# A change to a kernel

A Trainium2 kernel in raw Bass. Each change is traced through the code before it is run; then its result is given, and at the end why.

## The inputs

From the reference program:

~~~python
D_MODEL = 1024
BATCH = 1
SEQ = 256
DEPTH = 2
DEC_BATCH = 1
DEC_SEQ = 512
PAST_LEN = 128
GRID_W = 64
N_MEM = 256
BLOCK = 128
EPS = 1e-6
ROPE_THETA = 10000.0
NEG_INF = -1e30
A_HEADS = 8
A_KV_HEADS = 2
A_HEAD_DIM = 64
A_GROUP = A_HEADS // A_KV_HEADS
A_Q = A_HEADS * A_HEAD_DIM
A_KV = A_KV_HEADS * A_HEAD_DIM
B_HEADS = 8
B_Q_RANK = 384
B_KV_RANK = 256
B_NOPE = 64
B_ROPE = 32
B_V = 64
B_QK = B_NOPE + B_ROPE
C_HEADS = 8
C_KV_HEADS = 2
C_HEAD_DIM = 64
C_GROUP = C_HEADS // C_KV_HEADS
C_WINDOW = 128
C_Q = C_HEADS * C_HEAD_DIM
C_KV = C_KV_HEADS * C_HEAD_DIM
X_HEADS = 4
X_HEAD_DIM = 64
X_Q = X_HEADS * X_HEAD_DIM
N_BRANCH = 4
N_EXPERTS = 16
EC_FACTOR = 2
D_EXPERT = 1024
A_WIDTH = A_Q + 2 * A_KV
B_WIDTH = B_Q_RANK + B_KV_RANK + B_ROPE
C_WIDTH = C_Q + 2 * C_KV
X_WIDTH = X_Q
IN_A = 0
IN_B = IN_A + A_WIDTH
IN_C = IN_B + B_WIDTH
IN_X = IN_C + C_WIDTH
IN_G = IN_X + X_WIDTH
IN_WIDTH = IN_G + N_BRANCH * D_MODEL
BR_A = 0
BR_B = BR_A + A_Q
BR_X = BR_C + C_Q
~~~

The reference program's inputs, by name, type and shape:

~~~text
x_prompt: float32 [1, 256, 1024]
x_sample: float32 [1, 512, 1024]
mem_prompt: float32 [1, 256, 1024]
mem_sample: float32 [1, 256, 1024]
norm1_g: float32 [2, 1024]
w_in: float32 [2, 1024, 6560]
a_q_norm: float32 [2, 64]
a_k_norm: float32 [2, 64]
b_q_a_norm: float32 [2, 384]
b_w_q_b: float32 [2, 384, 768]
b_kv_a_norm: float32 [2, 256]
b_w_kv_b: float32 [2, 256, 1024]
b_q_norm: float32 [2, 96]
b_k_norm: float32 [2, 96]
c_q_norm: float32 [2, 64]
c_k_norm: float32 [2, 64]
c_sink: float32 [2, 8]
x_q_norm: float32 [2, 64]
x_k_norm: float32 [2, 64]
mem_norm_g: float32 [2, 1024]
w_mem_kv: float32 [2, 1024, 512]
w_branch: float32 [2, 1792, 1024]
w_out: float32 [2, 1024, 1024]
norm2_g: float32 [2, 1024]
w_router: float32 [2, 1024, 16]
w_gate_up: float32 [2, 16, 1024, 2048]
w_down: float32 [2, 16, 1024, 1024]
~~~

## The kernel

This version passes the check below. Parts that the changes do not touch are left out, as marked.

~~~python
from contextlib import ExitStack
import concourse.bass as bass
from concourse import mybir
F32 = mybir.dt.float32
F32R = mybir.dt.float32r
U32 = mybir.dt.uint32
ALU = mybir.AluOpType
ACT = mybir.ActivationFunctionType
AX = mybir.AxisListType
P = 128
DEPTH = 2
D = 1024
KD = D // P
SEQS = [(0, 2), (2, 4)]
NT = 6
NTOK = NT * P
MT = 4
# ... lines 18 to 21 left out
NE = 16
CAPS = [32, 64]
CAP = sum(CAPS)
# ... lines 25 to 40 left out
TILES = (2, 3, 4, 5, 0, 1)
# ... lines 42 to 44 left out
NSAMPLE = 4
# ... lines 46 to 48 left out
class Signal:
    def __init__(self, sem, n, unit=1, lead=LEAD):
        self.sem, self.n, self.unit, self.lead = sem, n, unit, lead
    def start(self, eng):
        if self.lead:
            eng.sem_inc(self.sem, self.lead * self.unit)
    def at(self, layer, k):
        return (layer * self.n + k + 1 + self.lead) * self.unit
# ... lines 57 to 102 left out
GPARTS = [(0, 256, 512), (0, 0, 256), (P, 256, 512), (P, 0, 256)]
# ... lines 104 to 113 left out
def gate_slots(name, chunk, chunks):
    per, front = PER[name], FRONT[name] if chunk == 0 else 0
    first, behind = FIRST[name] if chunk == 0 else 0, int(chunk == chunks - 1)
# ... lines 117 to 128 left out
FIRST = {"A": 1, "B": 1, "C": 2, "X": 1}
# ... lines 130 to 138 left out
def build(nc, x_in, mem_in, w, gains, tables, y_prompt, y_sample):
    ctx = ExitStack()
    with ctx:
        def sb(name, shape, dt=F32):
            return ctx.enter_context(nc.sbuf_tensor(name, shape, dt))
        signals = []
        def sig(name, n, unit=1, lead=LEAD):
            s = Signal(ctx.enter_context(nc.semaphore(name)), n, unit, lead)
            signals.append(s)
            return s
        def dma_sig(name, n):
            return sig(name, n, 16)
        x_acc = nc.dram_tensor("x_acc", [NTOK, D], F32)
        h_rows = nc.dram_tensor("h_rows", [NTOK, D], F32)
        o_rows = nc.dram_tensor("o_rows", [12 * P, NTOK], F32)
        g_cols = nc.dram_tensor("g_cols", [4 * D, NTOK], F32)
        fgs = sb("fgs", [P, 2, 512])
        wo_hi2b = nc.alloc_sbuf_tensor_at("wo_hi2b", [P, 2, 512], F32R, offset=nc.sbuf_base - 4096)
        mkv = sb("mkv", [P, MT, 2 * 4 * HD])
        ident = sb("ident", [P, P])
        ones = sb("ones", [P, P])
        eps_t = sb("eps_t", [P, 1])
        cosB = sb("cosB", [P, 2 * NT, ROPE])
        sinB = sb("sinB", [P, 2 * NT, ROPE])
        ndist = sb("ndist", [P, 7 * P])
        slopes = sb("slopes", [P, 8])
        sinks = sb("sinks", [P, 8])
        g_head = sb("g_head", [P, 6, HD])
        g_b = sb("g_b", [P, 2, BQK])
        g_bc = sb("g_bc", [P, QR + KVR])
        stat = sb("stat", [P, 64])
        stat_m = sb("stat_m", [P, 16])
        stat_c = sb("stat_c", [P, 84])
        row_ss = sb("row_ss", [P, MT + NT])
        row_rt = sb("row_rt", [P, MT + NT])
        nmax = sb("nmax", [P, 4])
        nraw = sb("nraw", [P, 4])
        psums = sb("psums", [P, 4])
        esink = sb("esink", [P, 4])
        prec = sb("prec", [P, 4])
        it_slope = sb("it_slope", [P, 4])
        it_sink = sb("it_sink", [P, 4])
        it_nsink = sb("it_nsink", [P, 4])
        wr = sb("wr", [P, KD, NE])
        lg = sb("lg", [P, NT, NE])
        rst = sb("rst", [P, NT, 4])
        val = sb("val", [NE, CAP])
        idu = sb("idu", [NE, CAP], U32)
        idf = sb("idf", [NE, CAP])
        valT = sb("valT", [CAP, NE])
# ... lines 189 to 194 stand in the diff
            def plan():
                at = [0]
                def take(name, shape, dt=F32):
# ... lines 198 to 207 left out
        rows_region = region("rows_region", 2 * KD * NTOK * 4)
# ... lines 209 to 230 left out
        hT_hi = take("hT_hi", [P, KD, NTOK], F32R)
        hT_lo = take("hT_lo", [P, KD, NTOK], F32R)
        take = rows_region()
        X2 = take("X2", [P, NT, D])
        g_n2 = take("g_n2", [P, D])
        H2 = take("H2", [P, 2, D])
        nscr2 = take("nscr2", [P, D])
        H2T = take("H2T", [P, KD, P])
        affT = take("affT", [NE, NTOK])
# ... lines 240 to 250 left out
        YS = take("YS", [CAP, D])
# ... lines 252 to 358 left out
        bank = [ctx.enter_context(nc.psum_tensor(f"bank{i}", [P, 512], F32)) for i in range(8)]
# ... lines 360 to 363 left out
                return (memT_hi if hi else memT_lo), slice(i * P, (i + 1) * P)
            return (hT_hi if hi else hT_lo), slice((i - MT) * P, (i - MT + 1) * P)
# ... lines 366 to 372 stand in the diff
        first_hi = ctx.enter_context(nc.semaphore("first_hi_made"))
        first_lo = ctx.enter_context(nc.semaphore("first_lo_made"))
# ... lines 375 to 381 stand in the diff
        g2_in = dma_sig("g2_in", 2)
        gn2_in = dma_sig("gn2_in", 1)
# ... lines 384 to 447 left out
        mt_hi = sig("mt_hi", KD)
        mt_lo = sig("mt_lo", KD)
# ... lines 450 to 452 left out
        x_in2 = dma_sig("x_in2", 1)
        out_mm = sig("out_mm", 12)
        out_ev = sig("out_ev", 12)
# ... lines 456 to 462 stand in the diff
        r2_ev = sig("r2_ev", 12)
        rl_mm = sig("rl_mm", 6)
        rl_max = sig("rl_max", 6)
        rl_exp = sig("rl_exp", 6)
        rl_aff = sig("rl_aff", 6)
        aff_t = sig("aff_t", 2)
        aff_ev = sig("aff_ev", 1)
# ... lines 470 to 476 left out
        xs_t = sig("xs_t", 2 * NE)
        xs_hi = sig("xs_hi", 2 * NE)
# ... lines 479 to 483 left out
        a_hi = sig("a_hi", 2 * NE)
        a_lo = sig("a_lo", 2 * NE)
# ... lines 486 to 491 stand in the diff
        zk = Z[:, 2, :, 0:2 * HD]
        k_twice = {"A": [Z[:, 3, :, h * P:(h + 1) * P] for h in range(2)], "C": [KC[h][:] for h in range(2)]}
# ... lines 494 to 509 left out
        def o_of(br, h, s):
            t0, nt = SEQS[s]
            r, c = slice(h % 2 * HD, (h % 2 + 1) * HD), slice(t0 * P, (t0 + nt) * P)
# ... lines 513 to 515 left out
        def o_bank(h, s, rows):
            return bank[5][rows, 0:SEQS[s][1] * P]
# ... lines 518 to 524 left out
                return v_parts(br)[:, t, h, :]
            return VL2[:, t, :]
        def kpn(ap):
# ... lines 528 to 533 stand in the diff
        block = ctx.enter_context(nc.Block())
        @block.sync
        def _(sp):
            def load_w(l, j, src, width, rows=KD):
# ... lines 538 to 552 left out
            def store_gate(l, g, i):
                row, t0, n = GPARTS[i]
                row += g * CW
                sp.wait_ge(fg_ev.sem, fg_ev.at(l, 4 * g + i))
                sp.dma_start(g_cols[row:row + P, t0:t0 + n], fgs[:, i % 2, 0:n]).then_inc(fg_out[i % 2].sem, 16)
            def load_memory(t0, n, done):
                sp.dma_start(xin[:, t0:t0 + n, :], mem_in[t0 * P:(t0 + n) * P, :].rearrange("(t p) n -> p t n", p=P))\
# ... lines 560 to 567 left out
            for l in range(DEPTH):
                def load_gain(t, name, done):
                    sp.dma_start(t, gains[name][bass.ds(l, 1), :].to_broadcast([P, t.shape[-1]]))\
# ... lines 571 to 600 left out
                sp.dma_start(sinks[:], gains["c_sink"][bass.ds(l, 1), :].to_broadcast([P, 8])).then_inc(g2_in.sem, 16)
# ... lines 602 to 650 left out
                sp.sem_inc(passed["sp"], 1)
# ... lines 652 to 659 left out
                def load_gates(p):
                    sp.dma_start(G[:, p % 2], g_cols[:, :].rearrange("(b q p) n -> p b q n", p=P, q=KD)
# ... lines 662 to 676 left out
                for i in range(2):
                    sp.wait_ge(fg_out[i].sem, fg_out[i].at(l, 2 * NGATE - 1))
                    sp.sem_inc(passed["sp"], 1)
                load_gates(0)
# ... lines 681 to 688 stand in the diff
                        load_branch(p + 2)
                    if p == 1:
                        load_o(2)
# ... lines 692 to 697 left out
                sp.dma_start(g_n2[:], gains["norm2_g"][bass.ds(l, 1), :].to_broadcast([P, D])).then_inc(gn2_in.sem, 16)
                def load_pair_m(ex, i):
                    r, c = i % 2 * 512, i // 2 * DE
                    sp.dma_start(mraw[:, i], kpn(w["w_gate_up"][bass.ds(ex, 1), r:r + 512, c:c + DE]))\
                      .then_inc(m_in_pair[i].sem, 16)
                def load_down(ex, i):
                    r, c = i // 2 * 512, i % 2 * 512
                    sp.dma_start(m_raw(8 + i), kpn(w["w_down"][bass.ds(ex, 1), r:r + 512, c:c + 512]))\
# ... lines 706 to 713 left out
                            load_down(ex, pos - 8)
                for i, t in enumerate(TILES):
                    if i == NT - 1:
# ... lines 717 to 724 stand in the diff
                for i in range(4):
# ... lines 726 to 735 stand in the diff
            pool.memset(ones[:], 1.0)
            pool.memset(eps_t[:], EPS)
            pool.drain()
# ... lines 739 to 745 stand in the diff
                nu = len(br.units)
                for u, (h, s, t, last) in enumerate(br.units):
                    pool.wait_ge(p_rec.sem, p_rec.at(l, br.unit0 + it * nu + u))
                    pool.sem_inc(passed["pool"], 1)
                    n = br.window(u)[1] * P
                    pool.tensor_scalar(PR[:, u % 3, 0:n], PR[:, u % 3, 0:n], prec[:, u % 4:u % 4 + 1], 1.0,
                                       ALU.mult, ALU.mult).then_inc(p_norm.sem, 1)
            for l in range(DEPTH):
# ... lines 754 to 757 left out
                for i in [*range(16), 16, 18, 20, 22]:
                    c = i % 8
                    pool.wait_ge(br_ev.sem, br_ev.at(l, 17 + 2 * i))
                    pool.tensor_tensor(mT[:, c, :], mT[:, c, :], gp[:, i % 2, :], ALU.add).then_inc(acc_made.sem, 1)
                def gather(e, col):
                    pool.tensor_copy(ig[:], idxT[:, bass.ds(col, 1)]).then_inc(ig_ok.sem, 1)
                    pool.wait_ge(ig_ok.sem, ig_ok.at(l, e - 1))
# ... lines 765 to 775 stand in the diff
                    .then_inc(xs_in.sem, 16)
                pool.tensor_copy(isc[:], idxT[:, 0:1]).then_inc(first_sent.sem, 1)
                def expert(e, first, last):
                    if not last:
                        col = 1 if first else pool.snap(e + 1)
                        pool.wait_ge(xs_t.sem, xs_t.at(l, 2 * e + 1))
                        pool.sem_inc(passed["pool"], 1)
# ... lines 783 to 799 stand in the diff
                    expert(e, False, False)
                expert(NE - 1, False, True)
        @block.scalar
        def _(act):
            def hi_gemm(l, slot, k, used, last_use):
                act.wait_ge(w_in_slot[slot].sem, w_in_slot[slot].at(l, k))
                act.wait_ge(used.sem, used.at(l, last_use))
                act.activation(whi[:, slot, :], wraw[:, slot, :], ACT.Copy).then_inc(hi_made.sem, 1)
            def hi_quarter(l, i, slot, k, used, last_use, part):
                if i == 0:
                    act.wait_ge(w_in_slot[slot].sem, w_in_slot[slot].at(l, k))
                    act.sem_inc(passed["act"], 1)
                    act.wait_ge(used.sem, used.at(l, last_use))
                c = slice(i * 512, (i + 1) * 512)
                act.activation(whi[:, slot, c], wraw[:, slot, c], ACT.Copy).then_inc(hi_part.sem, 1)
            def gate_copy(l, g, i):
# ... lines 816 to 818 left out
                act.activation(fgs[:, i % 2, 0:n], gate_banks[i % 2][:, 0:n], ACT.Copy).then_inc(fg_ev.sem, 1)
            def hi_moe(l, e, pos):
# ... lines 821 to 823 left out
                act.activation(m_hi(pos), m_raw(pos), ACT.Copy).then_inc(hi_made.sem, 1)
            def row_squares(l, n):
                act.wait_ge(xin_in[n].sem, xin_in[n].at(l, 0))
                act.sem_inc(passed["act"], 1)
# ... lines 828 to 831 left out
            def row_roots(l, n):
                i = slice(2 * n, 2 * n + 2)
                act.activation(row_rt[:, i], row_ss[:, i], ACT.Sqrt, bias=eps_t[:, 0:1], scale=1.0 / D).then_inc(row_root.sem, 1)
            def mem_copy(l, g):
                c = g // MT
                act.wait_ge(mem_mm.sem, mem_mm.at(l, g))
                act.activation(mkv[:, g % MT, c * CW:(c + 1) * CW], bank[4 + (g + 2) % 4][:, 0:CW], ACT.Copy)\
                   .then_inc(mem_ev.sem, 1)
            def row_high(l, i):
                act.wait_ge(row_turned.sem, row_turned.at(l, i))
                to, c = row_turned_to(i, True)
                for h in range(2):
                    ins = act.activation(to[:, 4 * h:4 * h + 4, c],
                                         row_bank(i, h)[:].rearrange("p (k n) -> p k n", k=4), ACT.Copy)
                ins.then_inc(row_hi.sem, 1)
            def z_copy(l, j, t):
# ... lines 848 to 850 left out
                if j < 5:
                    act.activation(Z[:, j - 2, t, :], b[:, 0:256], ACT.Copy).then_inc(z_ev.sem, 1)
                elif j < 7:
                    act.activation(ZB[:, t, (j - 5) * 256:(j - 4) * 256], b[:, 0:256], ACT.Copy).then_inc(z_ev.sem, 1)
                else:
                    act.activation(ZB[:, t, 512:640], b[:, 0:128], ACT.Copy)
                    act.activation(krope[:, t, :], b[:, 128:160], ACT.Copy).then_inc(z_ev.sem, 1)
# ... lines 858 to 895 left out
            def out_half(l, br, it, u):
# ... lines 897 to 901 left out
                act.activation(o_of(br, h, s), o_bank(h, s, slice(HD, P)), ACT.Copy).then_inc(o_half.sem, 1)
            def v_high(l, br, it):
                act.activation(v_parts(br)[:][..., 0:HD], v_raw(br, it), ACT.Copy).then_inc(v_hi.sem, 1)
            def o_high(l, b, k):
                if b < 3:
                    act.wait_ge(o_in[b].sem, o_in[b].at(l, 0))
                    act.sem_inc(passed["act"], 1)
                raw, hi, _ = o_parts(b)
                act.activation(hi[:, k, :], raw[:, k, :], ACT.Copy).then_inc(oc_hi.sem, 1)
            def merge_high(l, u):
                if u in (13, 15, 17, 19):
                    i = (u - 13) // 2
                    if i == 0:
                        act.wait_ge(mw_in[0].sem, mw_in[0].at(l, 0))
                        act.sem_inc(passed["act"], 1)
                        act.wait_ge(fg_mm.sem, fg_mm.at(l, 4 * 14 + 3))
                    raw, hi, _ = m_weight(0)
                    act.activation(hi[:, i, :], raw[:, i, :], ACT.Copy).then_inc(mw_hi.sem, 1)
                if u in (14, 16, 18, 20):
                    o_high(l, 0, (u - 14) // 2)
            def attend(l, br, it, halves):
# ... lines 923 to 948 left out
                for u, (h, s, t, last) in enumerate(br.units):
# ... lines 950 to 954 left out
                    t0, _ = SEQS[s]
# ... lines 956 to 982 left out
            def turned_ac(l, br, it):
                k0 = it * br.nprep + br.prep0
                prep_copies(l, k0, [(K2[:, 0, c:c + n], P, n) for c, n in ((0, 512), (512, 256))])
                for i in range(2, 6):
# ... lines 987 to 989 left out
                    act.activation(Q4[0:HD, 2 * j, c:c + n], b[0:HD, 0:n], ACT.Copy)
                    act.activation(Q4[HD:P, 2 * j + 1, c:c + n], b[HD:P, 0:n], ACT.Copy).then_inc(prep_ev.sem, 1)
# ... lines 992 to 996 left out
            for l in range(DEPTH):
                if l == 0:
                    def first_rows(i, loaded, value, done):
# ... lines 1000 to 1002 left out
                        act.activation(row_rt[:, i:i + 1], row_ss[:, i:i + 1], ACT.Sqrt, bias=eps_t[:, 0:1],
                                       scale=1.0 / D).then_inc(done, 1)
                    def first_high(h, loaded, value, done):
                        act.wait_ge(loaded, value)
                        c = slice(h * SLOT // 2, (h + 1) * SLOT // 2)
# ... lines 1008 to 1015 stand in the diff
                    row_high(l, 1)
                row_high(l, 2)
                row_high(l, 3)
# ... lines 1019 to 1028 left out
                row_high(l, MT)
                mem_copy(l, 6)
                row_high(l, MT + 1)
                mem_copy(l, 7)
                z_high(l, 3)
                for t in range(NT):
                    z_copy(l, 2, t)
                    if t + 2 < NT:
                        row_high(l, MT + t + 2)
# ... lines 1038 to 1060 left out
                for i2 in range(br.its // 2):
                    for sub in range(2):
# ... lines 1063 to 1077 left out
                        for t in range(NT):
                            act.wait_ge(z_mm.sem, z_mm.at(l, it * NT + (ZX * NT + t)))
                            act.sem_inc(passed["act"], 1)
# ... lines 1081 to 1099 left out
                def weight_high(w, used):
                    act.wait_ge(mw_in[w % 2].sem, mw_in[w % 2].at(l, w // 2))
                    act.sem_inc(passed["act"], 1)
                    act.wait_ge(used.sem, used.at(l, 4 * 15 + 3 if w == 1 else 8 * (w - 2) + 7))
                    raw, hi, _ = m_weight(w)
                    act.activation(hi, raw, ACT.Copy).then_inc(mw_hi.sem, 1)
                def out_high(q):
                    act.wait_ge(wo_in[q].sem, wo_in[q].at(l, 0))
                    act.sem_inc(passed["act"], 1)
# ... lines 1109 to 1116 left out
                def merged_high(c):
# ... lines 1118 to 1121 left out
                    act.sem_inc(passed["act"], 1)
                    act.activation(mT_hi[:, c, :], mT[:, c, :], ACT.Copy).then_inc(mt_hi.sem, 1)
# ... lines 1124 to 1145 left out
                for c in range(4, KD):
                    merged_high(c)
                def mean_square(i):
                    act.wait_ge(out_ev.sem, out_ev.at(l, 2 * i + 1))
                    act.activation(nscr2[:], X2[:, TILES[i], :], ACT.Square, accum_out=row_ss[:, i % 2:i % 2 + 1])
                    act.drain()
                    act.activation(row_rt[:, i % 2:i % 2 + 1], row_ss[:, i % 2:i % 2 + 1], ACT.Sqrt, bias=eps_t[:, 0:1],
                                   scale=1.0 / D).then_inc(r2_root.sem, 1)
                def turned_high(t, h):
                    act.wait_ge(rl_mm.sem, rl_mm.at(l, t - 1))
                    act.wait_ge(r2_turn.sem, r2_turn.at(l, 2 * t + h))
                    act.activation(H2T[:, 4 * h:4 * h + 4, :], bank[4 + h][:].rearrange("p (k n) -> p k n", k=4),
                                   ACT.Copy).then_inc(r2_ev.sem, 1)
                mean_square(0)
                for t in range(NT):
# ... lines 1161 to 1163 left out
                    turned_high(t, 1)
                    if t == NT - 1:
                        act.preload_act_table(ACT.Exp)
# ... lines 1167 to 1181 stand in the diff
                    act.wait_ge(turned.sem, turned.at(l, k))
                    act.activation(dst, bank[b][:, 0:4 * CAP].rearrange("p (k n) -> p k n", k=4), ACT.Copy)\
                       .then_inc(done.sem, 1)
                for h in range(2):
                    part_copies(l, xs_t, h, 7 - h, xsT_hi[:, 4 * h:4 * h + 4, :], xs_hi)
                def next_mem(pos):
                    if pos in (7, 8):
                        row_squares(l + 1, pos - 7)
# ... lines 1190 to 1194 left out
                    if pos == 10:
                        row_high(l + 1, 0)
                        row_high(l + 1, 1)
                def expert(e, last):
                    for pos in range(MPOS):
# ... lines 1200 to 1203 left out
                        if pos in (1, 5):
# ... lines 1205 to 1207 left out
                            act.activation(sg[:, i, :], bank[2 * i][0:CAP, :], ACT.Silu).then_inc(silu_ok.sem, 1)
# ... lines 1209 to 1214 left out
                        if pos in (10, 11):
# ... lines 1216 to 1218 left out
                            act.sem_inc(passed["act"], 1)
                            act.wait_ge(m_used.sem, m_used.at(l, MPOS * e + pos))
                            act.sem_inc(passed["act"], 1)
                            gate = valT[:, bass.ds(ex, 1)] if not last else valT[:, ex:ex + 1]
                            act.activation(YS[:, i * 512:(i + 1) * 512], bank[4 + i][0:CAP, :], ACT.Copy, scale=gate)\
                               .then_inc(y_ev.sem, 1)
                        if last and l + 1 < DEPTH:
# ... lines 1226 to 1231 left out
        def _(dve):
# ... lines 1233 to 1250 left out
            def row_low(l, i):
                dve.wait_ge(row_hi.sem, row_hi.at(l, i))
                (lo, c), (hi, _) = row_turned_to(i, False), row_turned_to(i, True)
                for h in range(2):
                    ins = dve.tensor_tensor(lo[:, 4 * h:4 * h + 4, c],
                                            row_bank(i, h)[:].rearrange("p (k n) -> p k n", k=4),
                                            hi[:, 4 * h:4 * h + 4, c], ALU.subtract)
                ins.then_inc(row_lo.sem, 1)
# ... lines 1259 to 1412 left out
            def attend(l, br, it, quarters):
# ... lines 1414 to 1423 left out
                def biased(u):
# ... lines 1425 to 1430 left out
                    dve.scalar_tensor_tensor(out=PR[:, u % 3, 0:n], in0=ndist[:, o:o + n], scalar=it_slope[:, h:h + 1],
                                             in1=score_banks[u % 3][:, 0:n], op0=ALU.mult, op1=ALU.add).then_inc(c_bias.sem, 1)
# ... lines 1433 to 1445 left out
                def outputs(u):
# ... lines 1447 to 1450 left out
                    dve.tensor_tensor(out, o_bank(h, s, slice(0, HD)), out, ALU.add).then_inc(o_ev.sem, 1)
# ... lines 1452 to 1472 left out
                for u, (h, s, t, last) in enumerate(br.units):
                    dve.wait_ge(p_exp.sem, p_exp.at(l, u0 + u))
                    m = slice(u % 4, u % 4 + 1)
                    if br.name == "C":
                        dve.tensor_tensor(psums[:, m], psums[:, m], esink[:, m], ALU.add).then_inc(c_sum.sem, 1)
# ... lines 1478 to 1513 left out
            for l in range(DEPTH):
                if l == 0:
                    def first_norm(i, made, value):
                        dve.wait_ge(made, value)
                        dve.reciprocal(row_rt[:, i:i + 1], row_rt[:, i:i + 1])
# ... lines 1519 to 1522 left out
                        c = slice(h * SLOT // 2, (h + 1) * SLOT // 2)
                        dve.tensor_tensor(wlo[:, 0, c], wraw[:, 0, c], whi[:, 0, c], ALU.subtract).then_inc(done, 1)
# ... lines 1525 to 1532 stand in the diff
                    dve.drain()
                    row_norm(l, 2)
                    row_low(l, 1)
                    row_norm(l, 3)
                for i in range(2 if l == 0 else 0, MT):
                    row_low(l, i)
# ... lines 1539 to 1542 left out
                row_low(l, MT)
                row_norms(l, 4)
                row_low(l, MT + 1)
                lo_gemm(l, 3, 1)
                for i in range(MT + 2, MT + NT):
                    row_low(l, i)
# ... lines 1549 to 1551 left out
                for i in (0, 2, 4):
                    dve.tensor_scalar(g_head[:, i, :], g_head[:, i, :], HD ** -0.5, None, ALU.mult)
                dve.tensor_scalar(g_b[:, 0, :], g_b[:, 0, :], BQK ** -0.5, None, ALU.mult)
                dve.drain()
                for i in (2, 4):
                    dve.tensor_tensor(g_head[:, i + 1, :], g_head[:, i, :], g_head[:, i + 1, :], ALU.mult)
# ... lines 1558 to 1612 left out
                for p in range(MSTEPS):
                    for i in range(4):
# ... lines 1615 to 1617 left out
                        for h, (t0, n) in enumerate(((256, 512), (0, 256))):
# ... lines 1619 to 1625 left out
                            dve.tensor_tensor(out, G[:, p % 2, i, t0:t0 + n], bank[q % 8][:, 0:n], ALU.mult).then_inc(br_ev.sem, 1)
                        if own:
                            dve.wait_ge(br_ev.sem, br_ev.at(l, 8 * p + 2 * i + 1))
                            dve.tensor_tensor(mT[:, c, :], mT[:, c, :], gp[:, 1, :], ALU.add).then_inc(acc_own.sem, 1)
# ... lines 1630 to 1646 left out
                def residual(g):
                    i, c = g // 2, g % 2
                    cols = slice(c * 512, (c + 1) * 512)
                    dve.wait_ge(out_mm.sem, out_mm.at(l, OUT_AT[g]))
                    x = X2[:, TILES[i], cols]
                    dve.tensor_tensor(x, x, bank[g % 4][:], ALU.add).then_inc(out_ev.sem, 1)
                    if i >= 2:
                        dve.wait_ge(h_out[i % 2].sem, h_out[i % 2].at(l, i // 2 - 1))
                    dve.wait_ge(out_ev.sem, out_ev.at(l, g))
                    dve.tensor_tensor(H2[:, i % 2, cols], x, g_n2[:, cols], ALU.mult).then_inc(xg_made.sem, 1)
                def inverse_root(i):
                    dve.wait_ge(r2_root.sem, r2_root.at(l, i))
                    dve.reciprocal(row_rt[:, i % 2:i % 2 + 1], row_rt[:, i % 2:i % 2 + 1]).then_inc(r2_inv.sem, 1)
                def affinity(i):
                    dve.wait_ge(rl_mm.sem, rl_mm.at(l, i))
                    dve.tensor_reduce(rst[:, i, 0:1], bank[6][:, 0:NE], AX.X, ALU.max, negate=True)
                    dve.drain()
                    dve.wait_ge(r2_inv.sem, r2_inv.at(l, i))
                    dve.tensor_tensor(rst[:, i, 3:4], rst[:, i, 0:1], row_rt[:, i % 2:i % 2 + 1], ALU.mult).then_inc(rl_max.sem, 1)
                    dve.wait_ge(rl_exp.sem, rl_exp.at(l, i))
                    dve.reciprocal(rst[:, i, 2:3], rst[:, i, 1:2])
                    dve.drain()
                    dve.tensor_scalar(lg[:, i, :], lg[:, i, :], rst[:, i, 2:3], None, ALU.mult).then_inc(rl_aff.sem, 1)
                def affinities_in(s):
                    t0, n = SEQS[s]
                    dve.wait_ge(aff_t.sem, aff_t.at(l, 1 - s))
                    dve.tensor_copy(affT[:, t0 * P:(t0 + n) * P], bank[6 + s][0:NE, 512 - n * P:512])
                    dve.drain()
                def best8(s, r):
                    t0, n = SEQS[s]
                    a = affT[:, t0 * P:(t0 + n) * P]
                    c = s * CAPS[0] + 8 * r
                    v = val[:, c:c + 8]
                    dve.max(v, a)
                    dve.drain()
                    dve.max_index(idu[:, c:c + 8], v, a)
                    if r + 1 < CAPS[s] // 8:
                        dve.match_replace(a, v, a, -1.0)
                    dve.drain()
                dve.wait_ge(x_in2.sem, x_in2.at(l, 0))
                dve.wait_ge(gn2_in.sem, gn2_in.at(l, 0))
                for i in range(NT):
                    if i == 2:
# ... lines 1690 to 1715 stand in the diff
                dve.wait_ge(top_t.sem, top_t.at(l, 0))
# ... lines 1717 to 1722 stand in the diff
                       .then_inc(done.sem, 1)
                dve.wait_ge(first_sent.sem, first_sent.at(l, 0))
                lo_moe(l, 0, 0)
# ... lines 1726 to 1730 left out
                def expert(e, last):
                    for pos in range(MPOS):
# ... lines 1733 to 1737 left out
                        if pos in (3, 7):
# ... lines 1739 to 1741 left out
                            dve.tensor_tensor(act_s[:, i * 512:(i + 1) * 512], sg[:, i, :], bank[2 * i + 1][0:CAP, :],
                                              ALU.mult).then_inc(act_ok.sem, 1)
# ... lines 1744 to 1749 left out
                        if last and l + 1 < DEPTH and pos in (8, 9):
                            row_norms(l + 1, pos - 8)
                        if last and l + 1 < DEPTH and pos == 10:
# ... lines 1753 to 1757 left out
        def _(pe):
            def product3(out, lhs_hi, lhs_lo, rhs_hi, rhs_lo, first, last):
                pe.matmul(out, lhs_hi, rhs_hi, start=first, stop=False)
# ... lines 1761 to 1794 left out
            def gate_part(l, g, i, m, j):
                c, t0, n = GPARTS[i]
# ... lines 1797 to 1885 left out
            for l in range(DEPTH):
                if l == 0:
                    row_turn(l, 0)
                for c in range(2):
                    if l or c:
                        pe.wait_ge(lo_made.sem, lo_made.at(l, c))
                    for m in range(MT):
                        g = c * MT + m
                        if l == 0 and g == 0:
# ... lines 1895 to 1899 left out
                            group3(bank[6][:, 0:CW], 0, 0, CW, memT_hi, memT_lo, range(KD // 2, KD)).then_inc(mem_mm.sem, 1)
# ... lines 1901 to 1927 left out
                pe.sem_inc(passed["pe"], 1)
# ... lines 1929 to 1961 left out
                for p in range(MSTEPS):
# ... lines 1963 to 1968 left out
                    for i in range(4):
                        c = slice((i if b < 3 else 4 * (p % 2) + i) * P, (i + 1 if b < 3 else 4 * (p % 2) + i + 1) * P)
                        for h, (t0, n) in enumerate(((256, 512), (0, 256))):
                            q = 8 * p + 2 * i + h
                            pe.wait_ge(br_ev.sem, br_ev.at(l, q - 8))
                            if q == 5:
                                pe.wait_ge(o_ev.sem, o_ev.at(l, 55))
                                pe.sem_inc(passed["pe"], 1)
                            if q == 6:
                                pe.wait_ge(fg_ev.sem, fg_ev.at(l, 4 * NGATE - 1))
                                pe.sem_inc(passed["pe"], 1)
# ... lines 1980 to 1983 left out
                def project(g, k0, k1):
                    i, c = g // 2, g % 2
                    if k0 == 0:
                        if i < 2:
                            pe.wait_ge(wo_lo_made.sem, wo_lo_made.at(l, 2 * c + 1))
                        pe.wait_ge(out_ev.sem, out_ev.at(l, g - 4))
                        pe.wait_ge(br_ev.sem, br_ev.at(l, 56 + g if g < 4 else 63))
                    t = slice(TILES[i] * P, (TILES[i] + 1) * P)
                    for k in range(k0, k1):
                        if g in (0, 2):
                            pe.wait_ge(mt_lo.sem, mt_lo.at(l, k))
                        ins = product3(bank[g % 4][:], mT_hi[:, k, t], mT_lo[:, k, t], wo_hi(2 * c + k // 4, k % 4),
                                       wo_lo(2 * c + k // 4)[:, k % 4, :], k == 0, k == KD - 1)
                    if k1 == KD:
                        ins.then_inc(out_mm.sem, 1)
                def turn_h(i, halves=(0, 1)):
                    for h in halves:
                        pe.wait_ge(xg_made.sem, xg_made.at(l, 2 * i + h))
                        pe.wait_ge(r2_ev.sem, r2_ev.at(l, 2 * (i - 1) + h))
                        for k in range(4):
                            kk = 4 * h + k
                            ins = pe.transpose(bank[4 + h][:, k * P:(k + 1) * P], H2[:, i % 2, kk * P:(kk + 1) * P], ident[:])
                        ins.then_inc(r2_turn.sem, 1)
                def route(i, halves=(0, 1)):
                    pe.wait_ge(rl_exp.sem, rl_exp.at(l, i - 1))
                    for h in halves:
                        pe.wait_ge(r2_ev.sem, r2_ev.at(l, 2 * i + h))
                        for k in range(4 * h, 4 * h + 4):
                            ins = pe.matmul(bank[6][:, 0:NE], H2T[:, k, :], wr[:, k, :], start=k == 0, stop=k == KD - 1)
                    if 1 in halves:
                        ins.then_inc(rl_mm.sem, 1)
                def turn_affinities(s):
                    i0, n = (NSAMPLE, NT - NSAMPLE) if s == 0 else (0, NSAMPLE)
                    pe.wait_ge(rl_aff.sem, rl_aff.at(l, i0 + n - 1))
                    pe.sem_inc(passed["pe"], 1)
                    for i in range(n):
                        c = 512 - (n - i) * P
                        ins = pe.transpose(bank[6 + s][0:NE, c:c + P], lg[:, i0 + i, :], ident[:])
                    ins.then_inc(aff_t.sem, 1)
                pe.wait_ge(g2_in.sem, g2_in.at(l, 1))
                for k0 in (0, 4):
                    for g in (0, 2):
                        project(g, k0, k0 + 4)
                project(1, 0, KD)
                project(3, 0, 4)
                turn_h(0)
                project(3, 4, KD)
                for i in range(2, NT):
# ... lines 2032 to 2037 stand in the diff
                    route(i - 1)
# ... lines 2039 to 2046 stand in the diff
                turn_affinities(0)
                pe.wait_ge(top_done.sem, top_done.at(l, 0))
# ... lines 2049 to 2054 stand in the diff
                        ins = pe.transpose(bank[b][:, k * CAP:(k + 1) * CAP], src[:, kk * P:(kk + 1) * P], ident[0:CAP, 0:CAP])
                    ins.then_inc(done.sem, 1)
                def turn_xs(e, h):
# ... lines 2058 to 2063 left out
                def expert(e, last):
                    pe.wait_ge(xs_lo.sem, xs_lo.at(l, 2 * e + 1))
                    for pos in range(MPOS):
                        pe.wait_ge(lo_made.sem, lo_made.at(l, m_lo_index(e, pos)))
                        wh, wl = m_hi(pos), m_lo(pos)
                        if pos < 8:
                            if pos % 4 == 0:
                                pe.wait_ge(act_ok.sem, act_ok.at(l, 2 * e + (pos // 4 - 2)))
                            out, hi, lo, half = bank[pos // 2][0:CAP, :], xsT_hi, xsT_lo, pos % 2
                        else:
# ... lines 2074 to 2078 left out
                            out, hi, lo = bank[4 + i][0:CAP, :], aT_hi, aT_lo
# ... lines 2080 to 2091 left out
                        if last and l + 1 < DEPTH and pos == 10:
# ... lines 2093 to 2121 left out
def kernel(**inputs):
# ... lines 2123 to 2128 left out
    def give(name, a):
        a = _np.ascontiguousarray(a)
        arrays[f"in_{name}_dram"] = a
        return nc.dram_tensor(f"in_{name}_dram", a.shape, _mybir.dt.from_np(a.dtype), kind="ExternalInput").ap()
# ... lines 2133 to 2144 left out
~~~

## The check

Each version is built for the chip and then run in the instruction-level simulator with its race detector on. The run must end, and the outputs must be finite and agree with the reference within bounds. A version can fail by a data race, a semaphore race, a deadlock, NaN or inf, wrong values, a read of memory that it has not written, or a refusal by the build. The simulator fills memory that was never written with NaN and refuses most reads of bytes that still belong to an earlier tile. The race detector takes semaphore waits and drains, with what follows from them, as order. Queue order serves between TensorE's matmuls and transposes, except in the row-tile case below; on another engine it does not order a compute instruction's write after an earlier compute instruction's read, whatever the distance. It also counts as data races, when nothing orders them, two engines on one PSUM bank and 32-partition quadrant, reads included; two matmuls from different row tiles of one tiling mode into one bank and quadrant; and two Pool instructions in which different Q7 cores both read or both write the same 16 partitions, the cores being counted from each operand's start partition. A wait on an engine's compute instruction covers its earlier compute instructions. Most reads of SBUF or PSUM bytes last written under another tensor's name are refused, padding included.

## Change 1, to the kernel above

~~~diff
--- before.py
+++ after.py
@@ -189,6 +189,8 @@
         idxT = sb("idxT", [CAP, NE], U32)
         ig = sb("ig", [CAP, 1], U32)
         isc = sb("isc", [CAP, 1], U32)
+        idxO = sb("idxO", [CAPS[1], NE], U32)
+        iso = sb("iso", [CAPS[1], 1], U32)
         def region(name, size):
             slab = sb(name, [P, size // 4])
             start = nc.sbuf_base - size
@@ -366,7 +368,6 @@
         prep_banks = [bank[i] for i in (0, 1, 2)]
         score_banks = [bank[i] for i in (0, 1, 2)]
         gate_banks = [bank[i] for i in (6, 7)]
-        s_x0 = ctx.enter_context(nc.semaphore("x0_stored"))
         first_row = ctx.enter_context(nc.semaphore("first_row_loaded"))
         first_root = ctx.enter_context(nc.semaphore("first_root_made"))
         first_w = ctx.enter_context(nc.semaphore("first_weights_loaded"))
@@ -375,7 +376,6 @@
         s_tab = ctx.enter_context(nc.semaphore("tables_loaded"))
         s_cst = ctx.enter_context(nc.semaphore("consts_made"))
         passed = {e: ctx.enter_context(nc.semaphore(f"passed_{e}")) for e in ("act", "pool", "pe", "dve", "sp")}
-        s_out = ctx.enter_context(nc.semaphore("outputs_stored"))
         row_gain_in = [dma_sig(f"row_gain_in{i}", 1) for i in range(2)]
         gains_in = dma_sig("gains_in", 10)
         krope_in = sig("krope_in", 4)
@@ -456,7 +456,8 @@
         r2_root = sig("r2_root", 6)
         xg_made = sig("xg_made", 12)
         r2_inv = sig("r2_inv", 6)
-        r2_normed = sig("r2_normed", 6)
+        r2_normed = sig("r2_normed", 5)
+        h_last = sig("h_last", 1)
         x_out = dma_sig("x_out", 6)
         h_out = [dma_sig(f"h_out{i}", 3) for i in range(2)]
         r2_turn = sig("r2_turn", 12)
@@ -486,6 +487,10 @@
         y_ev = sig("y_ev", 2 * NE)
         y_out = sig("y_out", NE, 16, 0)
         y_done = sig("y_done", NE)
+        yo_out = ctx.enter_context(nc.semaphore("sample_rows_added"))
+        out_turned = ctx.enter_context(nc.semaphore("out_index_turned"))
+        out_index = ctx.enter_context(nc.semaphore("out_index_made"))
+        iso_ok = ctx.enter_context(nc.semaphore("iso_copied"))
         def m_lo_index(e, pos):
             return NGEMM + e * MPOS + pos
         zq = Z[:, 0:2, :, :].rearrange("p c t n -> p (c t) n")
@@ -528,6 +533,11 @@
             return ap.rearrange("o (k p) n -> (o p) k n", p=P)
         def lay(t, l):
             return t[bass.ds(l, 1)]
+        def x_rows(l, t):
+            if l + 1 < DEPTH:
+                return x_acc[t * P:(t + 1) * P, :]
+            t0 = SEQS[1][0]
+            return y_prompt[t * P:(t + 1) * P, :] if t < t0 else y_sample[(t - t0) * P:(t - t0 + 1) * P, :]
         def start_signals(eng, n):
             for s in signals[n::5]:
                 s.start(eng)
@@ -681,8 +691,7 @@
                 load_gates(1)
                 load_out(0)
                 load_out(1)
-                sp.wait_ge(s_x0, 16)
-                sp.dma_start(X2[:], x_acc[:, :].rearrange("(t p) n -> p t n", p=P)).then_inc(x_in2.sem, 16)
+                sp.dma_start(X2[:], (x_acc if l else x_in)[:, :].rearrange("(t p) n -> p t n", p=P)).then_inc(x_in2.sem, 16)
                 for p in range(6):
                     sp.wait_ge(br_mm.sem, br_mm.at(l, 8 * p + 7))
                     if p + 2 < MWEIGHTS:
@@ -717,8 +726,9 @@
                         sp.wait_ge(out_mm.sem, out_mm.at(l, 11))
                         for n in range(3):
                             load_pair_m(l * NE, n)
+                        continue
                     sp.wait_ge(r2_normed.sem, r2_normed.at(l, i))
-                    sp.dma_start(x_acc[t * P:(t + 1) * P, :], X2[:, t, :]).then_inc(x_out.sem, 16)
+                    sp.dma_start(x_rows(l, t), X2[:, t, :]).then_inc(x_out.sem, 16)
                     sp.dma_start(h_rows[t * P:(t + 1) * P, :], H2[:, i % 2, :]).then_inc(h_out[i % 2].sem, 16)
                 sp.wait_ge(xs_in.sem, xs_in.at(l, 0))
                 load_pair_m(l * NE, 3)
@@ -726,10 +736,8 @@
                     load_down(l * NE, i)
                 with sp.Fori(0, NE - 1) as e:
                     m_loads(e)
+            sp.wait_ge(x_out.sem, x_out.at(DEPTH - 1, 5))
             sp.wait_ge(y_done.sem, y_done.at(DEPTH - 1, NE - 1))
-            sp.dma_start(y_prompt, x_acc[0:2 * P, :]).then_inc(s_out, 16)
-            sp.dma_start(y_sample, x_acc[2 * P:NTOK, :]).then_inc(s_out, 16)
-            sp.wait_ge(s_out, 32)
         @block.gpsimd
         def _(pool):
             start_signals(pool, 0)
@@ -739,7 +747,6 @@
             pool.affine_select(out=ident[:], in_=ones[:], compare_op=ALU.is_equal, fill=0.0, base=0,
                                pattern=[[-1, P]], channel_multiplier=1).then_inc(s_cst, 1)
             pool.wait_ge(xin_in[4].sem, (LEAD + 1) * 16)
-            pool.dma_start(x_acc[:, :], x_in).then_inc(s_x0, 16)
             for t, src in ((cosB, "cosB"), (sinB, "sinB"), (ndist, "ndist"), (slopes, "slopes")):
                 pool.dma_start(t[:], tables[src]).then_inc(s_tab, 16)
             def norm_p(l, br, it):
@@ -765,11 +772,15 @@
                     pool.sem_inc(passed["pool"], 1)
                     pool.indirect_dma_start(XS[:], None, h_rows[:, :], bass.IndirectOffsetOnAxis(ap=ig[:], axis=0))\
                         .then_inc(xs_in.sem, 16)
+                pool.wait_ge(r2_turn.sem, r2_turn.at(l, 2 * NT - 1))
+                pool.sem_inc(passed["pool"], 1)
+                pool.wait_ge(r2_inv.sem, r2_inv.at(l, NT - 1))
+                pool.sem_inc(passed["pool"], 1)
+                i = (NT - 1) % 2
+                pool.tensor_scalar(H2[:, i, :], H2[:, i, :], row_rt[:, i:i + 1], 1.0, ALU.mult, ALU.mult).then_inc(h_last.sem, 1)
                 for i in range(2):
                     pool.wait_ge(h_out[i].sem, h_out[i].at(l, 2))
                     pool.sem_inc(passed["pool"], 1)
-                pool.wait_ge(x_out.sem, x_out.at(l, 5))
-                pool.sem_inc(passed["pool"], 1)
                 pool.wait_ge(top_ev.sem, top_ev.at(l, 0))
                 pool.sem_inc(passed["pool"], 1)
                 pool.indirect_dma_start(XS[:], None, h_rows[:, :], bass.IndirectOffsetOnAxis(ap=idxT[:, 0:1], axis=0))\
@@ -783,17 +794,37 @@
                         gather(e + 1, col)
                     if not first:
                         pool.wait_ge(y_out.sem, y_out.at(l, e - 1))
+                        if l + 1 == DEPTH:
+                            pool.wait_ge(yo_out, e * 16)
                         pool.sem_inc(y_done.sem, 1)
                     col = e if first or last else pool.snap(e)
                     pool.tensor_copy(isc[:], idxT[:, bass.ds(col, 1)]).then_inc(isc_ok.sem, 1)
                     pool.wait_ge(isc_ok.sem, isc_ok.at(l, e))
                     pool.sem_inc(passed["pool"], 1)
+                    if l + 1 == DEPTH:
+                        if first:
+                            pool.wait_ge(out_index, 1)
+                        pool.tensor_copy(iso[:], idxO[:, bass.ds(col, 1)]).then_inc(iso_ok, 1)
+                        pool.wait_ge(iso_ok, e + 1)
+                        pool.sem_inc(passed["pool"], 1)
+                    if first:
+                        pool.wait_ge(x_out.sem, x_out.at(l, 5))
+                        pool.sem_inc(passed["pool"], 1)
                     pool.wait_ge(y_ev.sem, y_ev.at(l, 2 * e + 1))
                     pool.sem_inc(passed["pool"], 1)
-                    pool.indirect_dma_start(x_acc[:, :], bass.IndirectOffsetOnAxis(ap=isc[:], axis=0), YS[:], None,
-                                            compute_op=ALU.add).then_inc(y_out.sem, 16)
+                    if l + 1 < DEPTH:
+                        pool.indirect_dma_start(x_acc[:, :], bass.IndirectOffsetOnAxis(ap=isc[:], axis=0), YS[:], None,
+                                                compute_op=ALU.add).then_inc(y_out.sem, 16)
+                    else:
+                        n = CAPS[0]
+                        pool.indirect_dma_start(y_prompt, bass.IndirectOffsetOnAxis(ap=isc[0:n, :], axis=0), YS[0:n, :], None,
+                                                compute_op=ALU.add).then_inc(y_out.sem, 16)
+                        pool.indirect_dma_start(y_sample, bass.IndirectOffsetOnAxis(ap=iso[:], axis=0), YS[n:CAP, :], None,
+                                                compute_op=ALU.add).then_inc(yo_out, 16)
                     if last:
                         pool.wait_ge(y_out.sem, y_out.at(l, e))
+                        if l + 1 == DEPTH:
+                            pool.wait_ge(yo_out, (e + 1) * 16)
                         pool.sem_inc(y_done.sem, 1)
                 expert(0, True, False)
                 with pool.Fori(1, NE - 1) as e:
@@ -1008,8 +1039,8 @@
                         act.activation(whi[:, 0, c], wraw[:, 0, c], ACT.Copy).then_inc(done, 1)
                     first_rows(0, first_row, 16, first_root)
                     first_high(0, first_w, 16, first_hi)
+                    row_high(l, 0)
                     first_high(1, w_in_slot[0].sem, w_in_slot[0].at(l, 0), hi_made.sem)
-                    row_high(l, 0)
                     first_rows(1, xin_in[0].sem, xin_in[0].at(l, 0), row_root.sem)
                     row_squares(l, 1)
                     row_roots(l, 1)
@@ -1167,15 +1198,23 @@
                     act.wait_ge(rl_max.sem, rl_max.at(l, t))
                     act.activation(lg[:, t, :], bank[6][:, 0:NE], ACT.Exp, bias=rst[:, t, 3:4], scale=row_rt[:, t % 2:t % 2 + 1],
                                    accum_out=rst[:, t, 1:2]).then_inc(rl_exp.sem, 1)
-                    act.activation(H2[:, t % 2, :], H2[:, t % 2, :], ACT.Copy, scale=row_rt[:, t % 2:t % 2 + 1])\
-                       .then_inc(r2_normed.sem, 1)
+                    if t < NT - 1:
+                        act.wait_ge(r2_inv.sem, r2_inv.at(l, t))
+                        act.activation(H2[:, t % 2, :], H2[:, t % 2, :], ACT.Copy, scale=row_rt[:, t % 2:t % 2 + 1])\
+                           .then_inc(r2_normed.sem, 1)
+                    else:
+                        act.wait_ge(h_last.sem, h_last.at(l, 0))
+                        act.dma_start(h_rows[TILES[t] * P:(TILES[t] + 1) * P, :], H2[:, t % 2, :])\
+                           .then_inc(h_out[t % 2].sem, 16)
+                        act.dma_start(x_rows(l, TILES[t]), X2[:, TILES[t], :])\
+                           .then_inc(x_out.sem, 16)
+                    if t == NSAMPLE - 1:
+                        act.wait_ge(aff_t.sem, aff_t.at(l, 0))
+                        act.activation(affT[:, SEQS[1][0] * P:NTOK], bank[7][0:NE, :], ACT.Copy).then_inc(aff_ev.sem, 1)
                     if t + 1 < NT:
                         act.preload_act_table(ACT.Sqrt)
                     if t + 2 < NT:
                         mean_square(t + 1)
-                    if t == NSAMPLE - 1:
-                        act.wait_ge(aff_t.sem, aff_t.at(l, 0))
-                        act.activation(affT[:, SEQS[1][0] * P:NTOK], bank[7][0:NE, :], ACT.Copy).then_inc(aff_ev.sem, 1)
                 for pos in range(AHEAD):
                     hi_moe(l, 0, pos)
                 def part_copies(l, turned, k, b, dst, done):
@@ -1525,8 +1564,8 @@
                     dve.wait_ge(row_gain_in[0].sem, row_gain_in[0].at(l, 0))
                     first_norm(0, first_root, 1)
                     first_low(0, first_hi, 1, first_lo)
+                    row_low(l, 0)
                     first_low(1, hi_made.sem, hi_made.at(l, 0), lo_made.sem)
-                    row_low(l, 0)
                     first_norm(1, row_root.sem, row_root.at(l, 0))
                     dve.wait_ge(row_root.sem, row_root.at(l, 1))
                     dve.reciprocal(row_rt[:, 2:4], row_rt[:, 2:4])
@@ -1690,26 +1729,28 @@
                         affinity(0)
                     if i >= 1:
                         inverse_root(i - 1)
+                    if i == NSAMPLE:
+                        affinity(i - 1)
+                    residual(2 * i)
+                    if i == NSAMPLE:
+                        dve.wait_ge(aff_ev.sem, aff_ev.at(l, 0))
+                        for r in range(3):
+                            best8(1, r)
                     if i == NSAMPLE + 1:
-                        dve.wait_ge(aff_ev.sem, aff_ev.at(l, 0))
-                        best8(1, 0)
-                        best8(1, 1)
-                    residual(2 * i)
+                        best8(1, 6)
+                    if i >= 2 and i != NSAMPLE:
+                        affinity(i - 1)
                     if i == NSAMPLE + 1:
-                        best8(1, 2)
-                        best8(1, 3)
-                    if i >= 2:
-                        affinity(i - 1)
+                        best8(1, 7)
                     residual(2 * i + 1)
-                best8(1, 4)
+                    if i == NSAMPLE:
+                        for r in range(3, 6):
+                            best8(1, r)
                 inverse_root(NT - 1)
-                best8(1, 5)
                 affinity(NT - 1)
-                best8(1, 6)
                 affinities_in(0)
                 for r in range(CAPS[0] // 8):
                     best8(0, r)
-                best8(1, 7)
                 dve.tensor_copy(idf[:, 0:CAPS[0]], idu[:, 0:CAPS[0]])
                 dve.tensor_scalar(idf[:, CAPS[0]:CAP], idu[:, CAPS[0]:CAP], float(SEQS[1][0] * P), None, ALU.add)
                 dve.drain().then_inc(top_done.sem, 1)
@@ -1717,6 +1758,10 @@
                 dve.tensor_copy(valT[:], bank[4][0:CAP, 0:NE])
                 dve.tensor_copy(idxT[:], bank[5][0:CAP, 0:NE])
                 dve.drain().then_inc(top_ev.sem, 1)
+                if l + 1 == DEPTH:
+                    dve.wait_ge(out_turned, 1)
+                    dve.tensor_scalar(idxO[:], bank[3][0:CAPS[1], 0:NE], -float(SEQS[1][0] * P), 0.0, ALU.add, ALU.max)\
+                       .then_inc(out_index, 1)
                 def low_parts(hi_done, k, b, dst, hi, done):
                     dve.wait_ge(hi_done.sem, hi_done.at(l, k))
                     dve.tensor_tensor(dst, bank[b][:, 0:4 * CAP].rearrange("p (k n) -> p k n", k=4), hi, ALU.subtract)\
@@ -2032,6 +2077,15 @@
                     project(2 * i, 0, 4)
                     if i == 2:
                         route(0)
+                    if i == NSAMPLE:
+                        turn_h(i - 1)
+                        project(2 * i, 4, 7)
+                        route(i - 1)
+                        project(2 * i, 7, KD)
+                        project(2 * i + 1, 0, 4)
+                        turn_affinities(1)
+                        project(2 * i + 1, 4, KD)
+                        continue
                     project(2 * i, 4, KD)
                     turn_h(i - 1)
                     project(2 * i + 1, 0, 4)
@@ -2039,8 +2093,6 @@
                     if i == NT - 1:
                         turn_h(i, (0,))
                     project(2 * i + 1, 4, KD)
-                    if i == NSAMPLE:
-                        turn_affinities(1)
                 route(NT - 1, (0,))
                 turn_h(NT - 1, (1,))
                 route(NT - 1, (1,))
@@ -2049,6 +2101,8 @@
                 pe.sem_inc(passed["pe"], 1)
                 pe.transpose(bank[4][0:CAP, 0:NE], val[:], ident[0:NE, 0:NE])
                 pe.transpose(bank[5][0:CAP, 0:NE], idf[:], ident[0:NE, 0:NE]).then_inc(top_t.sem, 1)
+                if l + 1 == DEPTH:
+                    pe.transpose(bank[3][0:CAPS[1], 0:NE], idf[:, CAPS[0]:CAP], ident[0:NE, 0:NE]).then_inc(out_turned, 1)
                 def turn_part(src, h, b, done):
                     for k in range(4):
                         kk = 4 * h + k
~~~

### Trace

1. The diff by hunk.
- New tensors `idxO` [64,16] and `iso` [64,1].
- `s_x0` and `s_out` removed.
- `r2_normed` goes 6→5, and `h_last` is new with count 1.
- Plain semaphores `yo_out`, `out_turned`, `out_index`, `iso_ok` added.
- `x_rows` picks `x_acc`, `y_prompt` or `y_sample`.
- SP: X2 loads from `x_in` in layer 0, the store loop skips i=5, and the final copies are gone.
- Pool: the copy into `x_acc` is removed, H2 scaling of tile 5 is added, the `x_out` wait moves, and layer 1 gets two scatters.
- ACT/DVE: the layer 0 prologue order changes. ACT issues the tile 5 stores, and the affT copy moves up.
- DVE: `affinity` and `best8` are reordered, and `idxO` is made from bank 3.
- PE: i=4 is reordered, and a transpose into bank 3 is added.

2. X2 load, layer 0. Does anything still need `s_x0`? It guarded only the copy into `x_acc`, and the load now reads input `x_in`. X2 lies over hT. SP has already waited `fg_out[i].at(l, 2 * NGATE - 1)`, which follows `fg_ev` and the gate matmuls that read hT. In layer 0 all six tiles are stored through `x_rows(0,t)` = `x_acc` rows, so every row is written before the adds and the layer 1 load. The layer 1 wait on `y_done` is in left-out lines; the diff does not touch it.

3. Layer 1 destinations. `t0`=2. Tiles 0,1 go to `y_prompt` rows 0..255, and tiles 2..5 to `y_sample` rows 0..511. All are inside the shapes implied by the removed copies (256 and 512 rows).

4. PE/DVE/ACT order near i=4: is there a cycle? DVE at i=4: `inverse_root(3)`, `affinity(3)`, `residual(8)`, wait `aff_ev`, three `best8`, `residual(9)`, three `best8`. PE: project 8 k0..3, `turn_h(3)`, project 8 k4..6, `route(3)`, k7, project 9 k0..3, `turn_affinities(1)`, rest of 9.
`turn_h(3)` needs `xg_made` index 7, from `residual(7)` at i=3. `route(3)` needs `rl_exp(2)` and `r2_ev(7)`, available from ACT t=3's `turned_high`. `affinity(3)` then gets `rl_mm(3)` without needing any later DVE work. Projects 8 and 9 need `out_ev` 4 and 5, already made.
ACT t=3: exp, Copy, wait `aff_t(0)`, affT copy, then `mean_square(4)` waiting `out_ev(9)`. `turn_affinities(1)` needs `rl_aff(3)` only. So `aff_ev` comes, `residual(9)` runs, and `mean_square(4)` proceeds. No cycle. `residual(10)` needs `h_out[1]` at index 1, and `r2_normed(3)` precedes the `aff_t` wait on ACT.

5. PSUM in that stretch: project 8 accumulates in bank 0, `route` in bank 6, transposes in banks 4/5 and affinities in bank 7. Interrupting project 8 between k=6 and k=7 clears bits only in other banks. `route(4)` waits `rl_exp(3)`, which follows `rl_max(3)` and so DVE's reduction of bank 6.

6. `best8` order for the samples: 0,1,2 | 3,4,5 | 6 | 7. Each call ends in `drain`, and r=7 skips `match_replace`. The prompt rounds come later on columns 0..255 of `affT`. All 96 columns of `idu` and `val` are filled before `top_done`.

7. Last tile scaling. Pool waits `r2_turn` index 11, so PE has read H2[:,1] and DVE has written it through `xg_made` 11. It also waits `r2_inv` 5 for `row_rt[:,1]`. The form `tensor_scalar(..., pointer, 1.0, mult, mult)` in SBUF equals the one in `norm_p`. Could ACT's `h_last` wait block what Pool needs? `r2_inv(5)` needs `r2_root(5)`. The visible `mean_square(t+1)` stops at tile 4, so the tile 5 call is in lines 1161 to 1163, left out and unaltered. `turned_high(5,1)` and exp precede the wait, and PE's last turn does not depend on anything after it. Later writers of `row_rt` on ACT come after the `h_last` wait. No cycle on the printed lines.

8. ACT's stores. X2 tile 1 was written by residuals 10 and 11. Their `xg_made` reaches PE, then Pool through `r2_turn`, then ACT through `h_last`, so both stores are ordered. Does adding a second issuer to `h_out[1]` let a wait be met wrongly? Store 5 can start only after DVE's `residual(11)`, which has waited for store 3 in full. `x_out` is waited only at its full count of six. `r2_normed` is now incremented five times per layer with n=5, and SP reads i=0..4.

9. The moved `x_out` wait. The XS gather needs `h_rows`, and both `h_out` waits at index 2 remain. The adds into the accumulators still follow `x_out.at(l, 5)` in expert 0, and later experts follow on Pool. Could XS or another buffer behind `xs_in` lie over X2? The `rows_region` set that starts with `X2` takes 24+4+8+4+4+3=47 KiB, and what follows `affT` stands in left-out lines. That cannot be settled here. The printed lines show no overlap.

10. Bank 3. PE writes it after `top_done`, which follows DVE's last bank 3 read in `residual(11)`. Input [16,64] with identity [16,16] gives [64,16]. DVE waits `out_turned` 1 and reads it. The next bank 3 writer is the expert at pos 6, behind `xs_lo`, a DVE increment later than the `idxO` instruction. `idf[:,32:96]` holds index+256; minus 256 gives 0..511, exact in fp32. The read is PSUM to SBUF on VectorE, legal.

11. Layer 1 scatters. e=0: `isc` copy, wait `out_index` 1, `iso` copy, wait `iso_ok` 1, wait `x_out`, wait `y_ev` 1, then two DMAs with +16 each on separate semaphores. e=1: wait `y_out`, `yo_out` 16, then overwrite `isc`/`iso`, with `iso_ok` 2. e=14 waits 224. e=15 waits 240 first and 256 at the end. `y_done` rises only after both DMAs landed, so YS reuse stays guarded for both. `YS[0:32]` pairs with `isc[0:32]`, values below 256, and `YS[32:96]` with the 64 rows of `iso`. Rows within an expert come from distinct top picks. The Trainium skill, "DMA: Bandwidth & Descriptors", wants unique indices in one DMA and a wait between accumulates on the same bytes; both hold. Accumulating from GpSimd is the permitted path. The data start at partition 32 and indices at 0: the skill states no rule against it.

12. The kernel's end. SP waits `x_out` at (1,5) and `y_done` at (1,15); the latter covers all adds.

13. Prologue swap. ACT: `first_high(0)`, `row_high(0)`, `first_high(1)`. DVE: `first_low(0)`, `row_low(0)`, `first_low(1)`. `row_high(0)` needs PE's `row_turn(0)`, PE's first action in the loop, fed by `first_norm(0)`, which DVE does first. ACT's second half needs only a weight load. Both engines swap alike, so no cycle appears.

14. Space: under 100 bytes per partition, a small growth. Semaphores grow by three net; the total cannot be formed from the printed lines.

15. Weighing. No certain fault was found. The riskiest new access is the accumulate into `y_prompt`/`y_sample` beside the tile stores, closed by `pool.wait_ge(x_out.sem, x_out.at(l, 5))`. The remaining risk is the hidden aliasing of step 9, which would be a race. The forecast is a pass.

Verdict before the run: it passes the check (chance of passing: 77 in 100).

### Result

The version failed with a data race.

~~~text
RaceCondition: Single-core race (core 0)
WRITE(xsT_hi_73) without proper synchronization with prior op READ(X2_64) that updates x_out to 352, but this WRITE only waited on x_out >= 336. The prior op is SDMA packets on HWDGE queue of Activation (qActDynamicHW) engines 0,1,2,3,4,5,6,7,8,9,10,11,12,13,14,15 (#3 on engine 0).
Prior Instruction I-4538 : ACT DMACopy out=[dt.float32@x_acc_set+131072:[[1024, 128], [1, 1024]]] in=[dt.float32@X2_64_set+1024:[[6144, 128], [1, 1024]]] queue=qActDynamicHW mode=Copy oob_is_err=True cce_op=AluOpType.bypass single_packet=False ant_dge_precooked=True  update:S[x_out]+=16
Current Instruction I-4549 : ACT Activation wait:S[xs_t]>=17 out=[dt.float32r@xsT_hi_73_set:[[768, 128], [1, 384]]] in=[dt.float32@bank7_set:[[512, 128], [1, 384]], 0, 1, 0] func=ActivationFunctionType.Copy  update:S[xs_hi]++1
~~~

## Trying a fix

The prior line is ACT's store of tile 1 from `X2`, the sixth `x_out` increment. It reaches 352; 336 covers five stores. The current line is ACT's copy into `xsT_hi` in layer 0. Evidently these bytes overlap, and issuing the store does not finish its read. In the kernel before the change, Pool waited for `x_out.at(l, 5)` before the gather, so `xs_in`, PE's `turn_part` and `xs_t` carried that completion to the copy. The change moved the wait into `expert(0)`, behind the gather and `first_sent`. A repair must order every reuse of `X2` after the stores that read the reused bytes. Restoring the wait before the gather also covers SP's loads behind `xs_in` and DVE's `lo_moe` behind `first_sent`, likely over `X2` too. A wait on ACT alone would leave those open, if they do lie over `X2`.

~~~diff
--- before.py
+++ after.py
@@ -782,4 +782,6 @@
                     pool.wait_ge(h_out[i].sem, h_out[i].at(l, 2))
                     pool.sem_inc(passed["pool"], 1)
+                pool.wait_ge(x_out.sem, x_out.at(l, 5))
+                pool.sem_inc(passed["pool"], 1)
                 pool.wait_ge(top_ev.sem, top_ev.at(l, 0))
                 pool.sem_inc(passed["pool"], 1)
@@ -807,7 +809,4 @@
                         pool.tensor_copy(iso[:], idxO[:, bass.ds(col, 1)]).then_inc(iso_ok, 1)
                         pool.wait_ge(iso_ok, e + 1)
-                        pool.sem_inc(passed["pool"], 1)
-                    if first:
-                        pool.wait_ge(x_out.sem, x_out.at(l, 5))
                         pool.sem_inc(passed["pool"], 1)
                     pool.wait_ge(y_ev.sem, y_ev.at(l, 2 * e + 1))
~~~

The full `x_out` count now precedes the gather, and through it `xs_t`, `xs_in` and `first_sent`, so the reported copy is ordered after the store. The scatters follow on Pool in both layers. ACT issues the sixth store without waiting for the gather, so no cycle appears. No count or space changes. The remaining risk is a second fault in the layer 1 scatters, the bank 3 transpose or a hidden overlap; it weighs moderately. Chance of passing: 86 in 100.

The patched version passed the check.

The run confirms that the patched version passes the check; it was not run on a chip. The patch cures the race but orders more than the message requires: the message names only ACT's copy into `xsT_hi`, while the patch again holds the gather itself behind all six X2 stores, so that the moved wait is undone. The rest of the change stays. Whether `XS` lies over `X2`, so that the gather itself needs this wait, stands in left-out lines. That SP's loads and `lo_moe` reuse `X2`, and that "A wait on ACT alone would leave those open", are guesses at left-out lines.

## Why change 1 failed

ACT issues the sixth X2 store and later writes `xsT_hi` over bytes of `X2`. Issuing a DMA does not order its read of the source before the issuing engine's later compute writes; here that takes a wait from which the store's completion follows. Before the change, Pool's wait ahead of the gather gave that order through `xs_in` and `xs_t`. After it, nothing on the way to ACT's copy covers the sixth store, as the 336 against 352 in the message shows.

A chip is exposed too. By the Trainium skill's "DMA: Bandwidth & Descriptors", completion is not FIFO per issuing engine and only the full count shows that a transfer has ended, so ACT may overwrite rows still being stored.

The trace in hindsight. Step 9 went wrong. It followed the moved wait to "The adds into the accumulators", asked about buffers behind `xs_in`, and closed with "The printed lines show no overlap." It never listed the writes that had lost the order, among them the gather, SP's loads behind `xs_in`, the writes of `lo_moe` behind `first_sent`, ACT's `xsT_hi` copies, DVE's low parts and products that follow them, and ACT's write of `YS`, which raises `y_ev` and which the moved wait on Pool does not hold back.

Its own 47 KiB needed comparing with `region("rows_region", 2 * KD * NTOK * 4)`, which is 48 KiB. `YS` [96, 1024] takes 4 KiB and cannot follow `affT` in that plan. A further plan over the region was therefore likely, with expert buffers on top of X2. That made the moved wait a guard to keep, as the patched version does, or to replace.

Step 8 checked what comes before the ACT stores of X2, but not who overwrites their source afterwards. Step 15 kept the hidden aliasing as a remaining risk, but named the accumulates as the riskiest access, although the wait it quoted comes too late for the buffers. The `best8` order of step 6 and the semaphore count of step 14 hold.

To carry over. When a wait on a store's completion is moved below another operation, list the writes of that operation and every write that got its order after the store only through the wait's old place, and check each against the store's source bytes. Compare the sum of a region's buffers with its declared size to see whether later buffers must lie over it.
